# A change to a kernel

A Trainium2 kernel in Tile. Each change is traced through the code before it is run; then its result is given, and at the end why.

## The inputs

From the reference program:

~~~python
D_MODEL = 1024
BATCH = 1
SEQ = 256
DEPTH = 1
D_FF = 2816
A_HEADS = 8
A_HEAD_DIM = 64
A_WIDTH = A_HEADS * A_HEAD_DIM
MOBA_BLOCK = 256
MOBA_TOPK = 3
Q_CHUNK = 64
G_GROUPS = 8
G_CHUNK = 128
G_WIDTH = 512
G_GROUP_DIM = G_WIDTH // G_GROUPS
IN_WIDTH = 3 * A_WIDTH + 2 * G_WIDTH
N_BRANCHES = 2
EPS = 1e-6
kernel_name = "hybrid_moba_gmlp_macaron_block"
_drawn_inputs = setup_inputs
def setup_inputs(seed: int = 0) -> dict:
    key = jax.random.key(seed)
    ks = jax.random.split(key, 24)
    L, D = DEPTH, D_MODEL
    def w(k, shape, fan_in, mult=1.0):
        return jax.random.normal(k, shape, jnp.float32) * (mult * fan_in ** -0.5)
    def gain(k, shape):
        return 1.0 + 0.05 * jax.random.normal(k, shape, jnp.float32)
    def bias(k, shape, s=0.02):
        return s * jax.random.normal(k, shape, jnp.float32)
    return {
        "x": jax.random.normal(ks[0], (BATCH, SEQ, D), jnp.float32),
        "ffn1_norm": gain(ks[1], (L, D)),
        "ffn1_w_gate": w(ks[2], (L, D, D_FF), D),
        "ffn1_w_up": w(ks[3], (L, D, D_FF), D),
        "ffn1_w_down": w(ks[4], (L, D_FF, D), D_FF),
        "mix_norm": gain(ks[5], (L, D)),
        "w_in": w(ks[6], (L, D, IN_WIDTH), D),
        "gmlp_ln_g": gain(ks[7], (L, G_WIDTH)),
        "gmlp_ln_b": bias(ks[8], (L, G_WIDTH)),
        "gmlp_w_s": w(ks[9], (L, G_GROUPS, G_CHUNK, G_CHUNK), G_CHUNK, 0.5),
        "gmlp_b_s": 1.0 + bias(ks[10], (L, G_GROUPS, G_CHUNK), 0.05),
        "w_branch_attn": w(ks[11], (L, A_WIDTH, D), A_WIDTH),
        "w_branch_gmlp": w(ks[12], (L, G_WIDTH, D), G_WIDTH),
        "w_gate": w(ks[13], (L, D, N_BRANCHES * D), D),
        "b_gate": bias(ks[14], (L, N_BRANCHES * D)),
        "w_out": w(ks[15], (L, D, D), D),
        "ffn2_norm": gain(ks[16], (L, D)),
        "ffn2_w_gate": w(ks[17], (L, D, D_FF), D),
        "ffn2_w_up": w(ks[18], (L, D, D_FF), D),
        "ffn2_w_down": w(ks[19], (L, D_FF, D), D_FF),
        "final_norm": gain(ks[20], (D,)),
    }
def setup_inputs(seed=0):
    import zlib
    import numpy as np
    out = dict(_drawn_inputs(seed))
    spreads = {}
    factors = {'gmlp_ln_g': 8.0,
     'gmlp_ln_b': 34.678,
     'gmlp_b_s': 3.592,
     'b_gate': 8.0,
     'ffn2_norm': 3.061}
    for name, (base, spread) in spreads.items():
        noise = np.random.default_rng([zlib.crc32(name.encode()), seed]).standard_normal(out[name].shape)
        drawn = base * np.exp(spread * noise) if base else spread * noise
        out[name] = __import__('jax').numpy.asarray(drawn.astype(out[name].dtype))
    for name, factor in factors.items():
        out[name] = (out[name] * factor).astype(out[name].dtype)
    return out
~~~

## The kernel

This version passes the check below.

~~~python
from contextlib import ExitStack
import numpy as np
import concourse.bass as bass
import concourse.tile as tile
from concourse import mybir
from concourse._compat import with_exitstack
from concourse.masks import make_identity
F32 = mybir.dt.float32
F32R = mybir.dt.float32r
BF16 = mybir.dt.bfloat16
AF = mybir.ActivationFunctionType
ALU = mybir.AluOpType
AX = mybir.AxisListType
PSUM = bass.MemoryType.PSUM
P = 128
D = 1024
S = 256
NT = S // P
DFF = 2816
KB = D // P
FB = DFF // P
HEADS = 8
HD = 64
AW = HEADS * HD
GG = 8
GW = 512
EPS = 1e-6
UC = 256
RING = 5
RAW = 3
LOOK = 3
STAGED = 4
WARM = 14
CUTS0 = (0, 1, 2, 4, 6, 8)
CUTS1 = (0, 2, 4, 8)
@with_exitstack
def block_kernel(ctx, tc, t, out):
    nc = tc.nc
    consts = ctx.enter_context(tc.tile_pool(name="consts", bufs=1))
    rawp = ctx.enter_context(tc.tile_pool(name="rawp", bufs=RAW))
    wp = ctx.enter_context(tc.tile_pool(name="wp", bufs=RING))
    act = ctx.enter_context(tc.tile_pool(name="act", bufs=1))
    tmp = ctx.enter_context(tc.tile_pool(name="tmp", bufs=2))
    small = ctx.enter_context(tc.tile_pool(name="small", bufs=4))
    psum = ctx.enter_context(tc.tile_pool(name="psum", bufs=8, space=PSUM))
    def bank(name):
        return psum.tile([P, 512], F32, tag="ps", name=name)
    h = act.tile([P, NT, D], F32, tag="h", name="h")
    def norm_gain(ap, name):
        gb = consts.tile([P, ap.shape[-1]], F32, tag="gain", name=name)
        nc.sync.dma_start(gb, ap.to_broadcast([P, ap.shape[-1]]))
        return gb
    x0 = consts.tile([P, KB + S], F32, name="x0")
    nc.sync.dma_start(x0, t["xT"][:, :KB + S])
    ident = consts.tile([P, P], F32, name="ident")
    make_identity(nc, ident)
    nhalf = consts.tile([P, 1], F32, name="nhalf")
    nc.vector.memset(nhalf, -0.5)
    eps = consts.tile([P, 1], F32, name="eps")
    nc.vector.memset(eps, EPS)
    warm = small.tile([P, 1], F32, tag="warm", name="warm", bufs=1)
    nc.scalar.activation(warm, nhalf, AF.Silu)
    zeros = small.tile([P, S], BF16, tag="zeros", name="zeros", bufs=1)
    nc.vector.memset(zeros, 0.0)
    wps = bank("warm")
    for i in range(WARM):
        nc.tensor.matmul(wps[:, :S], zeros[:, :P], zeros, start=True, stop=True)
    units = []
    def add_units(name, n):
        first = len(units)
        units.extend((name, i) for i in range(n))
        return first
    NF = DFF // UC
    f1 = len(units)
    for u in range(NF):
        add_one = [("f1g", u), ("f1u", u)]
        units.extend(add_one)
    f1d = add_units("f1d", FB // 2)
    mv = add_units("v", 2)
    mgv = add_units("gv", 2)
    mq = add_units("qk", 4)
    mu = add_units("u", 2)
    mg = add_units("gate", 8)
    mb = len(units)
    for i in range(2):
        units.extend([("ba", i), ("bg", i)])
    mo = add_units("out", 4)
    f2 = len(units)
    for u in range(NF):
        units.extend([("f2g", u), ("f2u", u)])
    f2d = add_units("f2d", FB // 2)
    parts = {}
    loaded = [0]
    staging = [act.tile([P, FB, S], F32, tag=f"aT{p}", name=f"stage{p}") for p in "hl"]
    def stage(i, k, n):
        return staging[i // 2][:, i % 2 * KB + k:i % 2 * KB + k + n, :]
    def load_to(n, before=None):
        while loaded[0] < min(n, len(units)):
            i = loaded[0]
            loaded[0] += 1
            name, u = units[i]
            src = t[name][u]
            a, b = src.shape[1:]
            wh = wp.tile([P, a, b], F32R, tag="wh", name=f"wh{i}")
            wl = wp.tile([P, a, b], F32R, tag="wl", name=f"wl{i}")
            cuts = CUTS0 if i == 0 else CUTS1 if i == 1 else (0, a // 2, a)
            for k, end in zip(cuts, cuts[1:]):
                step = end - k
                if before:
                    before(k, step)
                raw = (stage(i, k, step) if i < STAGED else
                       rawp.tile([P, step, b], F32, tag="raw", name=f"raw{i}_{k}"))
                nc.sync.dma_start(raw, src[:, k:k + step, :])
                split(wh[:, k:k + step, :], wl[:, k:k + step, :], raw)
            parts[i] = wh, wl
    def unit(i):
        load_to(i + 1 + LOOK)
        return parts[i]
    def mm3(ps, st, mv_, first, last):
        (sh, sl), (mh, ml) = st, mv_
        nc.tensor.matmul(ps, sh, mh, start=first, stop=False)
        nc.tensor.matmul(ps, sh, ml, start=False, stop=False)
        nc.tensor.matmul(ps, sl, mh, start=False, stop=last)
    def split(hi, lo, src):
        nc.scalar.copy(hi, src)
        nc.vector.tensor_sub(lo, src, hi.bitcast(F32))
    def alloc_T(name, tags):
        return [tuple(act.tile([P, 4, S], F32R, tag=f"{tag}{p}", name=f"{name}{c}{p}") for p in "hl")
                for c, tag in enumerate(tags)]
    def block_of(nT, k):
        return nT[k // 4][0][:, k % 4, :], nT[k // 4][1][:, k % 4, :]
    def put_T(nT, src, j, half):
        ps = bank(f"tr{j}{half}")
        for b in range(4):
            nc.tensor.transpose(ps[:, b * P:(b + 1) * P], src[:, b * P:(b + 1) * P], ident)
        tk = slice(j * P, (j + 1) * P)
        split(nT[half][0][:, :, tk], nT[half][1][:, :, tk], ps.rearrange("p (b t) -> p b t", b=4))
    def gained(hh, gain, j, half):
        sl = slice(half * 512, half * 512 + 512)
        hg = tmp.tile([P, 512], F32, tag="hg", name=f"hg{j}{half}")
        nc.vector.tensor_mul(hg, hh[:, j, sl], gain[:, sl])
        return hg
    sums = {}
    def square_sum(hh, j, hf, name):
        if hf == 0:
            sums[name, j] = small.tile([P, 2], F32, tag="ss", name=f"ss{name}{j}")
        sq = tmp.tile([P, 512], BF16, tag="sq", name=f"sq{name}{j}{hf}", bufs=1)
        nc.scalar.activation(sq, hh[:, j, hf * 512:(hf + 1) * 512], AF.Square,
                             accum_out=sums[name, j][:, hf:hf + 1])
    def rstd_of(j, name):
        ss = sums.pop((name, j))
        ms = small.tile([P, 1], F32, tag="ms", name=f"ms{name}{j}")
        nc.vector.tensor_add(ms, ss[:, 0:1], ss[:, 1:2])
        nc.vector.tensor_scalar(ms, ms, 1.0 / D, EPS, op0=ALU.mult, op1=ALU.add)
        r = small.tile([P, 1], F32, tag="rstd", name=f"rstd{name}{j}")
        nc.gpsimd.tensor_tensor(r, ms, nhalf, op=ALU.pow)
        return r
    def rows_of(rs, name):
        ps = bank(f"rows{name}")
        for j in range(NT):
            nc.tensor.transpose(ps[:, j * P:(j + 1) * P], rs[j].to_broadcast([P, P]), ident)
        r = small.tile([P, S], F32, tag="rows", name=f"rowsb{name}", bufs=2)
        nc.scalar.copy(r, ps[:, :S])
        return r
    def by_weights(ps, i, nT, blk, kb=KB, k0=0, cols=None):
        wh, wl = unit(i)
        c = slice(blk * P, (blk + 1) * P)
        for k in range(kb):
            mm3(ps, (wh[:, k, c], wl[:, k, c]), block_of(nT, k0 + k), k == 0, k == kb - 1)
    def by_tokens(ps, i, nT, j):
        wh, wl = unit(i)
        tk = slice(j * P, (j + 1) * P)
        for k in range(KB):
            mm3(ps, tuple(p[:, tk] for p in block_of(nT, k)), (wh[:, k, :], wl[:, k, :]), k == 0, k == KB - 1)
    HALVES = ((0, 512), (512, 512))
    def down(i0, n_units, part_of, scale, hh, name, done, put=None, following=(), cuts=(HALVES, HALVES)):
        acc = {(j, c0): bank(f"acc{name}{j}{c0}") for j in range(NT) for c0, n in cuts[j]}
        K = 2 * n_units
        def part(i, kk, j, c0, n):
            wh, wl = unit(i0 + i)
            tk = slice(j * P, (j + 1) * P)
            k = 2 * i + kk
            c = slice(c0, c0 + n)
            mm3(acc[j, c0][:, :n], tuple(p[:, tk] for p in part_of(k)), (wh[:, kk, c], wl[:, kk, c]),
                k == 0, k == K - 1)
        for i in range(n_units - 2):
            for kk in range(2):
                for j in range(NT):
                    for c0, n in cuts[j]:
                        part(i, kk, j, c0, n)
        for j in range(NT):
            for hf, (c0, n) in enumerate(cuts[j]):
                for i in range(n_units - 2, n_units):
                    for kk in range(2):
                        part(i, kk, j, c0, n)
                sl = slice(c0, c0 + n)
                nc.vector.scalar_tensor_tensor(hh[:, j, sl], acc[j, c0][:, :n],
                                               scale, hh[:, j, sl], op0=ALU.mult, op1=ALU.add)
                done(hh, j, hf)
                if put and j == 1:
                    if hf == 0:
                        put(0, 0)
                        put(0, 1)
                    else:
                        for q in range(2):
                            put(1, q)
                            following[q]()
    def ffn_alloc(name):
        aT = (act.tile([P, FB, S], F32R, tag="aTh", name=f"{name}h"),
              act.tile([P, FB, S], F32R, tag="aTl", name=f"{name}l"))
        return aT, lambda k: (aT[0][:, k, :], aT[1][:, k, :])
    def gate_up(aT, ps, rows, name, f):
        gu = tmp.tile([P, 2, S], F32, tag="gu", name=f"gu{name}{f}")
        nc.vector.tensor_mul(gu, ps.rearrange("p (two t) -> p two t", two=2),
                             rows[:, None, :].to_broadcast([P, 2, S]))
        sg = tmp.tile([P, S], F32, tag="s", name=f"sg{name}{f}")
        nc.scalar.activation(sg, gu[:, 0, :], AF.Silu)
        a = tmp.tile([P, S], F32, tag="a", name=f"a{name}{f}")
        nc.vector.tensor_mul(a, sg, gu[:, 1, :])
        split(aT[0][:, f, :], aT[1][:, f, :], a)
    def ffn_blocks(i0, aT, nT, rows, name, fs):
        for f in fs:
            ps = bank(f"{name}gu{f}")
            by_weights(ps[:, :S], i0 + 2 * (f // 2), nT, f % 2)
            by_weights(ps[:, S:], i0 + 2 * (f // 2) + 1, nT, f % 2)
            gate_up(aT, ps, rows, name, f)
    nT = alloc_T("n1", ("nA", "nB"))
    xT = [act.tile([P, 4, S], F32, tag=f"nC{p}", name=f"xT{p}") for p in "hl"]
    def load_x(k, n):
        k0 = k % 4
        hi, lo = (p[:, k0:k0 + n, :] for p in nT[k // 4])
        if k:
            xk = xT[k // 4][:, k0:k0 + n, :]
            c = KB + k * S
            nc.sync.dma_start(xk, t["xT"][:, c:c + n * S].rearrange("p (k t) -> p k t", k=n))
        else:
            xk = x0[:, None, KB:]
        for q in range(n):
            g = x0[:, k + q:k + q + 1]
            nc.scalar.activation(hi[:, q, :], xk[:, q, :], AF.Identity, scale=g)
            nc.vector.scalar_tensor_tensor(lo[:, q, :], xk[:, q, :], g, hi[:, q, :].bitcast(F32),
                                           op0=ALU.mult, op1=ALU.subtract)
    load_to(1, load_x)
    load_to(STAGED)
    for j in range(NT):
        nc.sync.dma_start(h[:, j, :], t["x"][j * P:(j + 1) * P, :])
    aT, aT_block = ffn_alloc("f1")
    first = [bank(f"f1gu{f}") for f in range(4)]
    for i in range(4):
        wh, wl = unit(f1 + i)
        for k in range(KB):
            for b in range(2):
                c = slice(b * P, (b + 1) * P)
                mm3(first[i // 2 * 2 + b][:, i % 2 * S:(i % 2 + 1) * S], (wh[:, k, c], wl[:, k, c]),
                    block_of(nT, k), k == 0, k == KB - 1)
    rs = []
    for j in range(NT):
        for hf in range(2):
            square_sum(h, j, hf, "1")
        rs.append(rstd_of(j, "1"))
    rows = rows_of(rs, "1")
    for f, ps in enumerate(first):
        gate_up(aT, ps, rows, "f1", f)
    ffn_blocks(f1, aT, nT, rows, "f1", range(4, FB))
    gain2 = norm_gain(t["mix_norm"], "gain2")
    bgate = consts.tile([P, 2 * KB], F32, name="bgate")
    nc.sync.dma_start(bgate, t["b_gate"])
    bs = consts.tile([P, GG // 2, P], F32, name="bs")
    for two in range(2):
        nc.sync.dma_start(bs[two * HD:(two + 1) * HD],
                            t["b_s"][two:two + 1].to_broadcast([HD, GG // 2, P]))
    wsT = consts.tile([P, GG, P], F32, name="wsT")
    nc.sync.dma_start(wsT, t["w_sT"])
    nc.gpsimd.affine_select(out=wsT, in_=wsT, compare_op=ALU.is_ge, fill=0.0, base=0,
                            pattern=[[0, GG], [1, P]], channel_multiplier=-1)
    mask = consts.tile([P, P], F32, name="mask")
    nc.gpsimd.memset(mask, 0.0)
    nc.gpsimd.affine_select(out=mask, in_=mask, compare_op=ALU.is_ge, fill=-3.0e38,
                            base=0, pattern=[[-1, P]], channel_multiplier=1)
    nT2 = alloc_T("n2", ("nA", "nB"))
    rs2 = {}
    def to_norm(nT, gain, rs, name):
        hg = {}
        def done(new, j, hf):
            hg[j, hf] = gained(new, gain, j, hf)
            square_sum(new, j, hf, name)
            if hf:
                rs[j] = rstd_of(j, name)
        return done, lambda j, hf: put_T(nT, hg.pop((j, hf)), j, hf)
    pv = [None, None]
    def value(j, u):
        if u == 0:
            pv[j] = bank(f"pv{j}")
        by_tokens(pv[j][:, u * UC:(u + 1) * UC], mv + u, nT2, j)
    done, put = to_norm(nT2, gain2, rs2, "2")
    down(f1d, FB // 2, aT_block, 0.5, h, "h1", done, put,
         (lambda: value(0, 0), lambda: value(0, 1)))
    gain3 = norm_gain(t["ffn2_norm"], "gain3")
    mix_a = act.tile([P, FB, S], F32, tag="aTh", name="mix_a")
    mix_b = act.tile([P, FB, S], F32, tag="aTl", name="mix_b")
    gates = mix_a[:, :2 * KB, :]
    gv = mix_a[:, 2 * KB:2 * KB + 4, :].rearrange("p (j a) t -> p j (a t)", j=NT)
    va = mix_b[:, 0:4, :].rearrange("p (j a) t -> p j (a t)", j=NT)
    uT = mix_b[:, 4:8, :]
    lng = mix_a[:, 20:22, :].rearrange("p a t -> p (a t)")
    lnb = mix_b[:, 20:22, :].rearrange("p a t -> p (a t)")
    nc.sync.dma_start(lng, t["ln_g"].to_broadcast([P, GW]))
    nc.sync.dma_start(lnb, t["ln_b"].to_broadcast([P, GW]))
    prob = [mix_b[:, 8:12, :].rearrange("p a (b n) -> p (a b) n", b=2), mix_b[:, 12:20, :]]
    for u in range(2):
        value(1, u)
    for j in range(NT):
        nc.vector.tensor_scalar(va[:, j, :], pv[j], rs2[j], None, op0=ALU.mult)
    pgv = [bank(f"pgv{j}") for j in range(NT)]
    for u in range(2):
        for j in range(NT):
            by_tokens(pgv[j][:, u * UC:(u + 1) * UC], mgv + u, nT2, j)
    rows2 = rows_of(rs2, "2")
    for j in range(NT):
        nc.scalar.activation(gv[:, j, :], pgv[j], AF.Gelu_apprx_tanh, scale=rs2[j])
    def layer_norm(j):
        st = small.tile([P, 6], F32, tag="st", name=f"st{j}")
        nc.vector.bn_stats(st, gv[:, j, :])
        mvr = small.tile([P, 2], F32, tag="mvr", name=f"mvr{j}")
        nc.vector.bn_aggr(mvr, st)
        ve = small.tile([P, 1], F32, tag="ve", name=f"ve{j}")
        nc.vector.tensor_scalar(ve, mvr[:, 1:2], EPS, None, op0=ALU.add)
        r = small.tile([P, 1], F32, tag="lnr", name=f"lnr{j}")
        nc.gpsimd.tensor_tensor(r, ve, nhalf, op=ALU.pow)
        nc.vector.tensor_scalar(gv[:, j, :], gv[:, j, :], mvr[:, 0:1], r, op0=ALU.subtract, op1=ALU.mult)
        nc.vector.tensor_mul(gv[:, j, :], gv[:, j, :], lng)
        nc.vector.tensor_add(gv[:, j, :], gv[:, j, :], lnb)
    qT = act.tile([P, HEADS // 2, S], F32, tag="nCh", name="qT")
    kT = act.tile([P, HEADS // 2, S], F32, tag="nCl", name="kT")
    for f in range(8):
        pq = bank(f"pq{f}")
        by_weights(pq[:, :S], mq + f // 2, nT2, f % 2)
        nc.vector.tensor_mul((qT if f < 4 else kT)[:, f % 4, :], pq[:, :S], rows2)
    for j in range(NT):
        layer_norm(j)
    for f in range(4):
        pu = bank(f"pu{f}")
        by_weights(pu[:, :S], mu + f // 2, nT2, f % 2)
        us = tmp.tile([P, S], F32, tag="us", name=f"uz{f}")
        nc.vector.tensor_mul(us, pu[:, :S], rows2)
        nc.scalar.activation(uT[:, f, :], us, AF.Gelu_apprx_tanh)
    for j in range(NT):
        n = (j + 1) * P
        per = 512 // n
        pr = prob[j]
        pr2 = pr.rearrange("p (a two) n -> p a two n", two=2)
        for a0 in range(0, HEADS // 2, per):
            pair = [bank(f"sc{j}{a0}{two}") for two in range(2)]
            for a in range(per):
                for two in range(2):
                    r = slice(two * HD, (two + 1) * HD)
                    nc.tensor.matmul(pair[two][:, a * n:(a + 1) * n], qT[r, a0 + a, j * P:(j + 1) * P],
                                     kT[r, a0 + a, :n], start=True, stop=True)
            for two in range(2):
                ps = pair[two].rearrange("p (a n) -> p a n", a=per)
                to = pr2[:, a0:a0 + per, two, :]
                if j:
                    nc.scalar.copy(to[:, :, :n - P], ps[:, :, :n - P])
                nc.vector.tensor_add(to[:, :, n - P:], ps[:, :, n - P:],
                                     mask[:, None, :].to_broadcast([P, per, P]))
        mx = small.tile([P, HEADS], F32, tag="mx", name=f"mx{j}")
        nc.vector.tensor_reduce(mx, pr, axis=AX.X, op=ALU.max)
        nm = small.tile([P, HEADS], F32, tag="nm", name=f"nm{j}")
        nc.vector.tensor_scalar(nm, mx, -(HD ** -0.5), None, op0=ALU.mult)
        sm = small.tile([P, HEADS], F32, tag="sm", name=f"sm{j}")
        for hd in range(HEADS):
            nc.scalar.activation(pr[:, hd, :], pr[:, hd, :], AF.Exp, bias=nm[:, hd:hd + 1],
                                 scale=HD ** -0.5, accum_out=sm[:, hd:hd + 1])
        ri = small.tile([P, HEADS], F32, tag="ri", name=f"ri{j}")
        nc.vector.reciprocal(ri, sm)
        for hd in range(HEADS):
            nc.vector.tensor_scalar(pr[:, hd, :], pr[:, hd, :], ri[:, hd:hd + 1], None, op0=ALU.mult)
    def gate_block(f):
        pg = bank(f"pgate{f}")
        by_weights(pg[:, :S], mg + f // 2, nT2, f % 2)
        gz = tmp.tile([P, S], F32, tag="s", name=f"gz{f}")
        nc.vector.tensor_mul(gz, pg[:, :S], rows2)
        nc.scalar.activation(gates[:, f, :], gz, AF.Sigmoid, bias=bgate[:, f:f + 1])
    aoT, gmT = alloc_T("ag", ("nC", "nD"))
    def turn(hp):
        pk0, pk1 = bank(f"pk0{hp}"), bank(f"pk1{hp}")
        for a in range(2):
            hd = 2 * hp + a
            nc.tensor.transpose(pk0[:, a * S:a * S + P], prob[0][:, hd, :], ident)
            nc.tensor.transpose(pk0[:, a * S + P:a * S + S], prob[1][:, hd, :P], ident)
            nc.tensor.transpose(pk1[:, a * P:a * P + P], prob[1][:, hd, P:], ident)
        t0 = tmp.tile([P, 512], F32, tag="hg", name=f"pT0{hp}")
        nc.scalar.copy(t0, pk0)
        t1 = tmp.tile([P, S], F32, tag="a", name=f"pT1{hp}")
        nc.vector.tensor_copy(t1, pk1[:, :S])
        return t0, t1
    def attend(hp, t0, t1):
        po = bank(f"po{hp}")
        for a in range(2):
            hd = 2 * hp + a
            r = slice(a * HD, (a + 1) * HD)
            nc.tensor.matmul(po[r, :S], va[:, 0, hd * HD:(hd + 1) * HD], t0[:, a * S:(a + 1) * S],
                             start=True, stop=False)
            nc.tensor.matmul(po[r, P:S], va[:, 1, hd * HD:(hd + 1) * HD], t1[:, a * P:(a + 1) * P],
                             start=False, stop=True)
        split(aoT[0][:, hp, :], aoT[1][:, hp, :], po[:, :S])
    def spatial(gp):
        ps = bank(f"mix{gp}")
        for j in range(NT):
            for a in range(2):
                g = 2 * gp + a
                nc.tensor.matmul(ps[a * HD:(a + 1) * HD, j * P:(j + 1) * P],
                                 gv[:, j, g * HD:(g + 1) * HD], wsT[:, g, :], start=True, stop=True)
        m = tmp.tile([P, NT, P], F32, tag="s", name=f"mixb{gp}")
        nc.vector.tensor_add(m, ps[:, :S].rearrange("p (j i) -> p j i", j=NT),
                             bs[:, gp:gp + 1, :].to_broadcast([P, NT, P]))
        m2 = tmp.tile([P, S], F32, tag="us", name=f"gm{gp}")
        nc.vector.tensor_mul(m2, m.rearrange("p j i -> p (j i)"), uT[:, gp, :])
        split(gmT[0][:, gp, :], gmT[1][:, gp, :], m2)
    for f in range(2 * KB):
        if f >= 7 and f % 2 == 1 and f < 15:
            turned = turn((f - 7) // 2)
        gate_block(f)
        if f >= 8 and f % 2 == 0:
            attend(f // 2 - 4, *turned)
        if f % 2 == 1 and f < 8:
            spatial(f // 2)
    mT = alloc_T("mg", ("nA", "nB"))
    for f in range(KB):
        i = mb + 2 * (f // 4)
        pa, pg = bank(f"pa{f}"), bank(f"pgm{f}")
        by_weights(pa[:, :S], i, [aoT], f % 4, kb=4)
        by_weights(pg[:, :S], i + 1, [gmT], f % 4, kb=4)
        m0 = tmp.tile([P, S], F32, tag="s", name=f"m0{f}")
        nc.vector.tensor_mul(m0, pa[:, :S], gates[:, f, :])
        m1 = tmp.tile([P, S], F32, tag="us", name=f"m1{f}")
        nc.vector.tensor_mul(m1, pg[:, :S], gates[:, KB + f, :])
        m2 = tmp.tile([P, S], F32, tag="a", name=f"m2{f}")
        nc.vector.tensor_add(m2, m0, m1)
        split(*block_of(mT, f), m2)
    nT3 = alloc_T("n3", ("nC", "nD"))
    rs3 = {}
    pgu = [[None, None], [None, None]]
    def first_columns(j, i):
        pgu[j][i] = bank(f"f2{'gu'[i]}{j}")
        by_tokens(pgu[j][i][:, :UC], f2 + i, nT3, j)
    done, put = to_norm(nT3, gain3, rs3, "3")
    down(mo, 4, lambda k: block_of(mT, k), 1.0, h, "h2", done, put,
         (lambda: first_columns(0, 0), lambda: first_columns(0, 1)))
    gain4 = norm_gain(t["final_norm"], "gain4")
    aT, aT_block = ffn_alloc("f2")
    for i in range(2):
        first_columns(1, i)
    rows = rows_of(rs3, "3")
    a0 = []
    for j in range(NT):
        s = tmp.tile([P, UC], F32, tag="s", name=f"s{j}")
        nc.scalar.activation(s, pgu[j][0][:, :UC], AF.Silu, scale=rs3[j])
        a0.append(tmp.tile([P, UC], F32, tag="us", name=f"a0{j}"))
        nc.vector.scalar_tensor_tensor(a0[j], pgu[j][1][:, :UC], rs3[j], s, op0=ALU.mult, op1=ALU.mult)
    ffn_blocks(f2, aT, nT3, rows, "f2", [2])
    for j in range(NT):
        pt = bank(f"f2t{j}")
        for b in range(2):
            nc.tensor.transpose(pt[:, b * P:(b + 1) * P], a0[j][:, b * P:(b + 1) * P], ident)
        tk = slice(j * P, (j + 1) * P)
        split(aT[0][:, 0:2, tk], aT[1][:, 0:2, tk], pt[:, :UC].rearrange("p (b t) -> p b t", b=2))
    ffn_blocks(f2, aT, nT3, rows, "f2", range(3, FB))
    last_cuts = (HALVES, ((0, 512), (512, 256), (768, 256)))
    ms, o = {}, {}
    def done3(new, j, i):
        c0, n = last_cuts[j][i]
        sl = slice(c0, c0 + n)
        if i == 0:
            o[j] = act.tile([P, D], F32, tag=f"n{'CD'[j]}h", name=f"o{j}")
        ss = small.tile([P, 1], F32, tag="ss", name=f"ss4{j}{i}")
        sq = tmp.tile([P, 512], BF16, tag="sq", name=f"sq4{j}{i}", bufs=1)
        nc.scalar.activation(sq[:, :n], new[:, j, sl], AF.Square, scale=D ** -0.5, accum_out=ss)
        nc.vector.tensor_mul(o[j][:, sl], new[:, j, sl], gain4[:, sl])
        m = small.tile([P, 1], F32, tag="ms", name=f"ms4{j}{i}")
        nc.gpsimd.tensor_add(m, ss, ms[j] if i else eps)
        ms[j] = m
        if c0 + n < D:
            return
        r = small.tile([P, 1], F32, tag="rstd", name=f"rstd4{j}")
        nc.gpsimd.tensor_tensor(r, m, nhalf, op=ALU.pow)
        y, rows = o[j], slice(j * P, (j + 1) * P)
        if j == 0:
            nc.scalar.activation(y[:, :512], y[:, :512], AF.Copy, scale=r)
            nc.gpsimd.tensor_mul(y[:, 512:], y[:, 512:], r.to_broadcast([P, 512]))
        else:
            nc.vector.tensor_scalar(y[:, :256], y[:, :256], r, None, op0=ALU.mult)
            nc.scalar.activation(y[:, 256:512], y[:, 256:512], AF.Copy, scale=r)
            nc.vector.tensor_scalar(y[:, 512:], y[:, 512:], r, None, op0=ALU.mult)
        nc.sync.dma_start(out[rows, :512], y[:, :512])
        nc.sync.dma_start(out[rows, 512:], y[:, 512:])
    down(f2d, FB // 2, aT_block, 0.5, h, "h3", done3, cuts=last_cuts)
def _packed(inputs):
    def cols(w, k, c):
        kk, n = w.shape
        return w.reshape(kk // P, P, n // c, c).transpose(2, 1, 0, 3)
    def rows(w):
        kk, n = w.shape
        return w.reshape(kk // (2 * P), 2, P, n).transpose(0, 2, 1, 3)
    a = {k: np.asarray(v) for k, v in inputs.items()}
    w_in = a["w_in"][0]
    got = {
        "x": a["x"][0],
        "xT": np.concatenate([a["ffn1_norm"][0].reshape(KB, P).T,
                              a["x"][0].reshape(S, KB, P).transpose(2, 1, 0).reshape(P, -1)], 1),
        "f1g": cols(a["ffn1_w_gate"][0], D, UC), "f1u": cols(a["ffn1_w_up"][0], D, UC),
        "f1d": rows(a["ffn1_w_down"][0]),
        "f2g": cols(a["ffn2_w_gate"][0], D, UC), "f2u": cols(a["ffn2_w_up"][0], D, UC),
        "f2d": rows(a["ffn2_w_down"][0]),
        "qk": cols(w_in[:, :2 * AW], D, UC), "v": cols(w_in[:, 2 * AW:3 * AW], D, UC),
        "u": cols(w_in[:, 3 * AW:3 * AW + GW], D, UC), "gv": cols(w_in[:, 3 * AW + GW:], D, UC),
        "gate": cols(a["w_gate"][0], D, UC),
        "ba": cols(a["w_branch_attn"][0], AW, 512), "bg": cols(a["w_branch_gmlp"][0], GW, 512),
        "out": rows(a["w_out"][0]),
        "mix_norm": a["mix_norm"], "ffn2_norm": a["ffn2_norm"],
        "final_norm": a["final_norm"][None],
        "ln_g": a["gmlp_ln_g"], "ln_b": a["gmlp_ln_b"],
        "b_gate": a["b_gate"][0].reshape(2 * KB, P).T,
        "b_s": a["gmlp_b_s"][0].reshape(GG // 2, 2, P).transpose(1, 0, 2),
        "w_sT": a["gmlp_w_s"][0].transpose(2, 0, 1),
    }
    return {k: np.ascontiguousarray(v) for k, v in got.items()}
def kernel(**inputs):
    import concourse.bacc as bacc
    from concourse.bass_utils import run_bass_kernel_spmd
    nc = bacc.Bacc("TRN2", target_bir_lowering=False, num_devices=1)
    arrays, t = {}, {}
    for name, a in _packed(inputs).items():
        arrays[f"in_{name}"] = a
        t[name] = nc.dram_tensor(f"in_{name}", a.shape, mybir.dt.from_np(a.dtype), kind="ExternalInput").ap()
    out = nc.dram_tensor("out_dram", (S, D), F32, kind="ExternalOutput").ap()
    with tile.TileContext(nc) as tc:
        with tc.manual_schedule(engines={mybir.EngineType.PE, mybir.EngineType.SP}):
            block_kernel(tc, t, out)
    r = run_bass_kernel_spmd(nc, [arrays], core_ids=[0])
    return r.results[0]["out_dram"].reshape(1, S, D)
~~~

## The check

Each version is built for the chip and then run in the instruction-level simulator with its race detector on. The run must end, and the outputs must be finite and agree with the reference within bounds. A version can fail by a data race, a semaphore race, a deadlock, NaN or inf, wrong values, a read of memory that it has not written, or a refusal by the build. The simulator fills memory that was never written with NaN and refuses most reads of bytes that still belong to an earlier tile. Tile gives a tile its slot at its first write; tiles of one tag take their slots in the order in which the code first writes them, while other ready work may be reordered; a deadlock over slots is found when the kernel is built.

## Change 1, to the kernel above

~~~diff
--- before.py
+++ after.py
@@ -101,8 +101,7 @@
             name, u = units[i]
             src = t[name][u]
             a, b = src.shape[1:]
-            wh = wp.tile([P, a, b], F32R, tag="wh", name=f"wh{i}")
-            wl = wp.tile([P, a, b], F32R, tag="wl", name=f"wl{i}")
+            w = wp.tile([P, a, 2, b], F32R, tag="w", name=f"w{i}")
             cuts = CUTS0 if i == 0 else CUTS1 if i == 1 else (0, a // 2, a)
             for k, end in zip(cuts, cuts[1:]):
                 step = end - k
@@ -111,30 +110,46 @@
                 raw = (stage(i, k, step) if i < STAGED else
                        rawp.tile([P, step, b], F32, tag="raw", name=f"raw{i}_{k}"))
                 nc.sync.dma_start(raw, src[:, k:k + step, :])
-                split(wh[:, k:k + step, :], wl[:, k:k + step, :], raw)
-            parts[i] = wh, wl
+                split(w[:, k:k + step, 0, :], w[:, k:k + step, 1, :], raw)
+            parts[i] = w
     def unit(i):
         load_to(i + 1 + LOOK)
         return parts[i]
+    def mm_side(ps, st, both, first, last):
+        sh, sl = st
+        n = both.shape[-1]
+        m = both.rearrange("p two n -> p (two n)")
+        def low():
+            nc.tensor.matmul(ps[:, n:], sl, both[:, 0, :], start=False, stop=False)
+        if last:
+            low()
+        nc.tensor.matmul(ps, sh, m, start=first, stop=last)
+        if not last:
+            low()
     def mm3(ps, st, mv_, first, last):
         (sh, sl), (mh, ml) = st, mv_
         nc.tensor.matmul(ps, sh, mh, start=first, stop=False)
         nc.tensor.matmul(ps, sh, ml, start=False, stop=False)
         nc.tensor.matmul(ps, sl, mh, start=False, stop=last)
+    def collect(to, ps):
+        lo = tmp.tile([P, S], F32, tag="lo", name="lo")
+        nc.scalar.copy(lo, ps[:, S:])
+        nc.vector.tensor_add(to, ps[:, :S], lo)
     def split(hi, lo, src):
         nc.scalar.copy(hi, src)
         nc.vector.tensor_sub(lo, src, hi.bitcast(F32))
     def alloc_T(name, tags):
-        return [tuple(act.tile([P, 4, S], F32R, tag=f"{tag}{p}", name=f"{name}{c}{p}") for p in "hl")
-                for c, tag in enumerate(tags)]
+        return [act.tile([P, 4, 2, S], F32R, tag=tag, name=f"{name}{c}") for c, tag in enumerate(tags)]
+    def both_of(nT, k):
+        return nT[k // 4][:, k % 4]
     def block_of(nT, k):
-        return nT[k // 4][0][:, k % 4, :], nT[k // 4][1][:, k % 4, :]
+        return both_of(nT, k)[:, 0, :], both_of(nT, k)[:, 1, :]
     def put_T(nT, src, j, half):
         ps = bank(f"tr{j}{half}")
         for b in range(4):
             nc.tensor.transpose(ps[:, b * P:(b + 1) * P], src[:, b * P:(b + 1) * P], ident)
         tk = slice(j * P, (j + 1) * P)
-        split(nT[half][0][:, :, tk], nT[half][1][:, :, tk], ps.rearrange("p (b t) -> p b t", b=4))
+        split(nT[half][:, :, 0, tk], nT[half][:, :, 1, tk], ps.rearrange("p (b t) -> p b t", b=4))
     def gained(hh, gain, j, half):
         sl = slice(half * 512, half * 512 + 512)
         hg = tmp.tile([P, 512], F32, tag="hg", name=f"hg{j}{half}")
@@ -162,26 +177,28 @@
         r = small.tile([P, S], F32, tag="rows", name=f"rowsb{name}", bufs=2)
         nc.scalar.copy(r, ps[:, :S])
         return r
-    def by_weights(ps, i, nT, blk, kb=KB, k0=0, cols=None):
-        wh, wl = unit(i)
+    def by_weights(name, i, nT, blk, kb=KB):
+        ps, w = bank(name), unit(i)
         c = slice(blk * P, (blk + 1) * P)
         for k in range(kb):
-            mm3(ps, (wh[:, k, c], wl[:, k, c]), block_of(nT, k0 + k), k == 0, k == kb - 1)
-    def by_tokens(ps, i, nT, j):
-        wh, wl = unit(i)
+            mm_side(ps, (w[:, k, 0, c], w[:, k, 1, c]), both_of(nT, k), k == 0, k == kb - 1)
+        return ps
+    def by_tokens(name, i, nT, j):
+        ps, w = bank(name), unit(i)
         tk = slice(j * P, (j + 1) * P)
         for k in range(KB):
-            mm3(ps, tuple(p[:, tk] for p in block_of(nT, k)), (wh[:, k, :], wl[:, k, :]), k == 0, k == KB - 1)
+            mm_side(ps, tuple(p[:, tk] for p in block_of(nT, k)), w[:, k], k == 0, k == KB - 1)
+        return ps
     HALVES = ((0, 512), (512, 512))
     def down(i0, n_units, part_of, scale, hh, name, done, put=None, following=(), cuts=(HALVES, HALVES)):
         acc = {(j, c0): bank(f"acc{name}{j}{c0}") for j in range(NT) for c0, n in cuts[j]}
         K = 2 * n_units
         def part(i, kk, j, c0, n):
-            wh, wl = unit(i0 + i)
+            w = unit(i0 + i)
             tk = slice(j * P, (j + 1) * P)
             k = 2 * i + kk
             c = slice(c0, c0 + n)
-            mm3(acc[j, c0][:, :n], tuple(p[:, tk] for p in part_of(k)), (wh[:, kk, c], wl[:, kk, c]),
+            mm3(acc[j, c0][:, :n], tuple(p[:, tk] for p in part_of(k)), (w[:, kk, 0, c], w[:, kk, 1, c]),
                 k == 0, k == K - 1)
         for i in range(n_units - 2):
             for kk in range(2):
@@ -209,10 +226,8 @@
         aT = (act.tile([P, FB, S], F32R, tag="aTh", name=f"{name}h"),
               act.tile([P, FB, S], F32R, tag="aTl", name=f"{name}l"))
         return aT, lambda k: (aT[0][:, k, :], aT[1][:, k, :])
-    def gate_up(aT, ps, rows, name, f):
-        gu = tmp.tile([P, 2, S], F32, tag="gu", name=f"gu{name}{f}")
-        nc.vector.tensor_mul(gu, ps.rearrange("p (two t) -> p two t", two=2),
-                             rows[:, None, :].to_broadcast([P, 2, S]))
+    def gate_up(aT, gu, rows, name, f):
+        nc.vector.tensor_mul(gu, gu, rows[:, None, :].to_broadcast([P, 2, S]))
         sg = tmp.tile([P, S], F32, tag="s", name=f"sg{name}{f}")
         nc.scalar.activation(sg, gu[:, 0, :], AF.Silu)
         a = tmp.tile([P, S], F32, tag="a", name=f"a{name}{f}")
@@ -220,47 +235,48 @@
         split(aT[0][:, f, :], aT[1][:, f, :], a)
     def ffn_blocks(i0, aT, nT, rows, name, fs):
         for f in fs:
-            ps = bank(f"{name}gu{f}")
-            by_weights(ps[:, :S], i0 + 2 * (f // 2), nT, f % 2)
-            by_weights(ps[:, S:], i0 + 2 * (f // 2) + 1, nT, f % 2)
-            gate_up(aT, ps, rows, name, f)
+            gu = tmp.tile([P, 2, S], F32, tag="gu", name=f"gu{name}{f}")
+            for i in range(2):
+                collect(gu[:, i, :], by_weights(f"{name}{'gu'[i]}{f}", i0 + 2 * (f // 2) + i, nT, f % 2))
+            gate_up(aT, gu, rows, name, f)
     nT = alloc_T("n1", ("nA", "nB"))
-    xT = [act.tile([P, 4, S], F32, tag=f"nC{p}", name=f"xT{p}") for p in "hl"]
+    xT = act.tile([P, KB, S], F32, tag="nC", name="xT")
     def load_x(k, n):
-        k0 = k % 4
-        hi, lo = (p[:, k0:k0 + n, :] for p in nT[k // 4])
         if k:
-            xk = xT[k // 4][:, k0:k0 + n, :]
+            xk = xT[:, k:k + n, :]
             c = KB + k * S
             nc.sync.dma_start(xk, t["xT"][:, c:c + n * S].rearrange("p (k t) -> p k t", k=n))
         else:
             xk = x0[:, None, KB:]
         for q in range(n):
             g = x0[:, k + q:k + q + 1]
-            nc.scalar.activation(hi[:, q, :], xk[:, q, :], AF.Identity, scale=g)
-            nc.vector.scalar_tensor_tensor(lo[:, q, :], xk[:, q, :], g, hi[:, q, :].bitcast(F32),
+            hi, lo = block_of(nT, k + q)
+            nc.scalar.activation(hi, xk[:, q, :], AF.Identity, scale=g)
+            nc.vector.scalar_tensor_tensor(lo, xk[:, q, :], g, hi.bitcast(F32),
                                            op0=ALU.mult, op1=ALU.subtract)
     load_to(1, load_x)
     load_to(STAGED)
     for j in range(NT):
         nc.sync.dma_start(h[:, j, :], t["x"][j * P:(j + 1) * P, :])
     aT, aT_block = ffn_alloc("f1")
-    first = [bank(f"f1gu{f}") for f in range(4)]
+    first = act.tile([P, 4, 2, S], F32, tag="nD", name="first")
     for i in range(4):
-        wh, wl = unit(f1 + i)
+        w = unit(f1 + i)
+        ps = [bank(f"f1{'gu'[i % 2]}{i // 2 * 2 + b}") for b in range(2)]
         for k in range(KB):
             for b in range(2):
                 c = slice(b * P, (b + 1) * P)
-                mm3(first[i // 2 * 2 + b][:, i % 2 * S:(i % 2 + 1) * S], (wh[:, k, c], wl[:, k, c]),
-                    block_of(nT, k), k == 0, k == KB - 1)
+                mm_side(ps[b], (w[:, k, 0, c], w[:, k, 1, c]), both_of(nT, k), k == 0, k == KB - 1)
+        for b in range(2):
+            collect(first[:, i // 2 * 2 + b, i % 2, :], ps[b])
     rs = []
     for j in range(NT):
         for hf in range(2):
             square_sum(h, j, hf, "1")
         rs.append(rstd_of(j, "1"))
     rows = rows_of(rs, "1")
-    for f, ps in enumerate(first):
-        gate_up(aT, ps, rows, "f1", f)
+    for f in range(4):
+        gate_up(aT, first[:, f], rows, "f1", f)
     ffn_blocks(f1, aT, nT, rows, "f1", range(4, FB))
     gain2 = norm_gain(t["mix_norm"], "gain2")
     bgate = consts.tile([P, 2 * KB], F32, name="bgate")
@@ -287,11 +303,9 @@
             if hf:
                 rs[j] = rstd_of(j, name)
         return done, lambda j, hf: put_T(nT, hg.pop((j, hf)), j, hf)
-    pv = [None, None]
+    pv = {}
     def value(j, u):
-        if u == 0:
-            pv[j] = bank(f"pv{j}")
-        by_tokens(pv[j][:, u * UC:(u + 1) * UC], mv + u, nT2, j)
+        pv[j, u] = by_tokens(f"pv{j}{u}", mv + u, nT2, j)
     done, put = to_norm(nT2, gain2, rs2, "2")
     down(f1d, FB // 2, aT_block, 0.5, h, "h1", done, put,
          (lambda: value(0, 0), lambda: value(0, 1)))
@@ -309,15 +323,17 @@
     prob = [mix_b[:, 8:12, :].rearrange("p a (b n) -> p (a b) n", b=2), mix_b[:, 12:20, :]]
     for u in range(2):
         value(1, u)
-    for j in range(NT):
-        nc.vector.tensor_scalar(va[:, j, :], pv[j], rs2[j], None, op0=ALU.mult)
-    pgv = [bank(f"pgv{j}") for j in range(NT)]
+    for (j, u), ps in pv.items():
+        lo = tmp.tile([P, UC], F32, tag="lo", name=f"vl{j}{u}")
+        nc.scalar.activation(lo, ps[:, UC:], AF.Copy, scale=rs2[j])
+        nc.vector.scalar_tensor_tensor(va[:, j, u * UC:(u + 1) * UC], ps[:, :UC], rs2[j], lo,
+                                       op0=ALU.mult, op1=ALU.add)
     for u in range(2):
         for j in range(NT):
-            by_tokens(pgv[j][:, u * UC:(u + 1) * UC], mgv + u, nT2, j)
+            collect(gv[:, j, u * UC:(u + 1) * UC], by_tokens(f"pgv{j}{u}", mgv + u, nT2, j))
     rows2 = rows_of(rs2, "2")
     for j in range(NT):
-        nc.scalar.activation(gv[:, j, :], pgv[j], AF.Gelu_apprx_tanh, scale=rs2[j])
+        nc.scalar.activation(gv[:, j, :], gv[:, j, :], AF.Gelu_apprx_tanh, scale=rs2[j])
     def layer_norm(j):
         st = small.tile([P, 6], F32, tag="st", name=f"st{j}")
         nc.vector.bn_stats(st, gv[:, j, :])
@@ -330,19 +346,17 @@
         nc.vector.tensor_scalar(gv[:, j, :], gv[:, j, :], mvr[:, 0:1], r, op0=ALU.subtract, op1=ALU.mult)
         nc.vector.tensor_mul(gv[:, j, :], gv[:, j, :], lng)
         nc.vector.tensor_add(gv[:, j, :], gv[:, j, :], lnb)
-    qT = act.tile([P, HEADS // 2, S], F32, tag="nCh", name="qT")
-    kT = act.tile([P, HEADS // 2, S], F32, tag="nCl", name="kT")
+    qk = act.tile([P, 2 * (HEADS // 2), S], F32, tag="nC", name="qk")
+    qT, kT = qk[:, :4], qk[:, 4:]
     for f in range(8):
-        pq = bank(f"pq{f}")
-        by_weights(pq[:, :S], mq + f // 2, nT2, f % 2)
-        nc.vector.tensor_mul((qT if f < 4 else kT)[:, f % 4, :], pq[:, :S], rows2)
+        collect(qk[:, f, :], by_weights(f"pq{f}", mq + f // 2, nT2, f % 2))
+        nc.vector.tensor_mul(qk[:, f, :], qk[:, f, :], rows2)
     for j in range(NT):
         layer_norm(j)
     for f in range(4):
-        pu = bank(f"pu{f}")
-        by_weights(pu[:, :S], mu + f // 2, nT2, f % 2)
         us = tmp.tile([P, S], F32, tag="us", name=f"uz{f}")
-        nc.vector.tensor_mul(us, pu[:, :S], rows2)
+        collect(us, by_weights(f"pu{f}", mu + f // 2, nT2, f % 2))
+        nc.vector.tensor_mul(us, us, rows2)
         nc.scalar.activation(uT[:, f, :], us, AF.Gelu_apprx_tanh)
     for j in range(NT):
         n = (j + 1) * P
@@ -376,10 +390,9 @@
         for hd in range(HEADS):
             nc.vector.tensor_scalar(pr[:, hd, :], pr[:, hd, :], ri[:, hd:hd + 1], None, op0=ALU.mult)
     def gate_block(f):
-        pg = bank(f"pgate{f}")
-        by_weights(pg[:, :S], mg + f // 2, nT2, f % 2)
         gz = tmp.tile([P, S], F32, tag="s", name=f"gz{f}")
-        nc.vector.tensor_mul(gz, pg[:, :S], rows2)
+        collect(gz, by_weights(f"pgate{f}", mg + f // 2, nT2, f % 2))
+        nc.vector.tensor_mul(gz, gz, rows2)
         nc.scalar.activation(gates[:, f, :], gz, AF.Sigmoid, bias=bgate[:, f:f + 1])
     aoT, gmT = alloc_T("ag", ("nC", "nD"))
     def turn(hp):
@@ -403,7 +416,7 @@
                              start=True, stop=False)
             nc.tensor.matmul(po[r, P:S], va[:, 1, hd * HD:(hd + 1) * HD], t1[:, a * P:(a + 1) * P],
                              start=False, stop=True)
-        split(aoT[0][:, hp, :], aoT[1][:, hp, :], po[:, :S])
+        split(aoT[:, hp, 0, :], aoT[:, hp, 1, :], po[:, :S])
     def spatial(gp):
         ps = bank(f"mix{gp}")
         for j in range(NT):
@@ -416,7 +429,7 @@
                              bs[:, gp:gp + 1, :].to_broadcast([P, NT, P]))
         m2 = tmp.tile([P, S], F32, tag="us", name=f"gm{gp}")
         nc.vector.tensor_mul(m2, m.rearrange("p j i -> p (j i)"), uT[:, gp, :])
-        split(gmT[0][:, gp, :], gmT[1][:, gp, :], m2)
+        split(gmT[:, gp, 0, :], gmT[:, gp, 1, :], m2)
     for f in range(2 * KB):
         if f >= 7 and f % 2 == 1 and f < 15:
             turned = turn((f - 7) // 2)
@@ -428,22 +441,22 @@
     mT = alloc_T("mg", ("nA", "nB"))
     for f in range(KB):
         i = mb + 2 * (f // 4)
-        pa, pg = bank(f"pa{f}"), bank(f"pgm{f}")
-        by_weights(pa[:, :S], i, [aoT], f % 4, kb=4)
-        by_weights(pg[:, :S], i + 1, [gmT], f % 4, kb=4)
         m0 = tmp.tile([P, S], F32, tag="s", name=f"m0{f}")
-        nc.vector.tensor_mul(m0, pa[:, :S], gates[:, f, :])
         m1 = tmp.tile([P, S], F32, tag="us", name=f"m1{f}")
-        nc.vector.tensor_mul(m1, pg[:, :S], gates[:, KB + f, :])
+        collect(m0, by_weights(f"pa{f}", i, [aoT], f % 4, kb=4))
+        nc.vector.tensor_mul(m0, m0, gates[:, f, :])
+        collect(m1, by_weights(f"pgm{f}", i + 1, [gmT], f % 4, kb=4))
+        nc.vector.tensor_mul(m1, m1, gates[:, KB + f, :])
         m2 = tmp.tile([P, S], F32, tag="a", name=f"m2{f}")
         nc.vector.tensor_add(m2, m0, m1)
         split(*block_of(mT, f), m2)
     nT3 = alloc_T("n3", ("nC", "nD"))
     rs3 = {}
-    pgu = [[None, None], [None, None]]
+    gu0 = {}
     def first_columns(j, i):
-        pgu[j][i] = bank(f"f2{'gu'[i]}{j}")
-        by_tokens(pgu[j][i][:, :UC], f2 + i, nT3, j)
+        if i == 0:
+            gu0[j] = tmp.tile([P, 2, UC], F32, tag="gu", name=f"f2gu0{j}")
+        collect(gu0[j][:, i, :], by_tokens(f"f2{'gu'[i]}{j}", f2 + i, nT3, j))
     done, put = to_norm(nT3, gain3, rs3, "3")
     down(mo, 4, lambda k: block_of(mT, k), 1.0, h, "h2", done, put,
          (lambda: first_columns(0, 0), lambda: first_columns(0, 1)))
@@ -455,9 +468,9 @@
     a0 = []
     for j in range(NT):
         s = tmp.tile([P, UC], F32, tag="s", name=f"s{j}")
-        nc.scalar.activation(s, pgu[j][0][:, :UC], AF.Silu, scale=rs3[j])
+        nc.scalar.activation(s, gu0[j][:, 0, :], AF.Silu, scale=rs3[j])
         a0.append(tmp.tile([P, UC], F32, tag="us", name=f"a0{j}"))
-        nc.vector.scalar_tensor_tensor(a0[j], pgu[j][1][:, :UC], rs3[j], s, op0=ALU.mult, op1=ALU.mult)
+        nc.vector.scalar_tensor_tensor(a0[j], gu0[j][:, 1, :], rs3[j], s, op0=ALU.mult, op1=ALU.mult)
     ffn_blocks(f2, aT, nT3, rows, "f2", [2])
     for j in range(NT):
         pt = bank(f"f2t{j}")
@@ -472,7 +485,7 @@
         c0, n = last_cuts[j][i]
         sl = slice(c0, c0 + n)
         if i == 0:
-            o[j] = act.tile([P, D], F32, tag=f"n{'CD'[j]}h", name=f"o{j}")
+            o[j] = act.tile([P, 2 * D], F32, tag=f"n{'CD'[j]}", name=f"o{j}")
         ss = small.tile([P, 1], F32, tag="ss", name=f"ss4{j}{i}")
         sq = tmp.tile([P, 512], BF16, tag="sq", name=f"sq4{j}{i}", bufs=1)
         nc.scalar.activation(sq[:, :n], new[:, j, sl], AF.Square, scale=D ** -0.5, accum_out=ss)
@@ -484,7 +497,7 @@
             return
         r = small.tile([P, 1], F32, tag="rstd", name=f"rstd4{j}")
         nc.gpsimd.tensor_tensor(r, m, nhalf, op=ALU.pow)
-        y, rows = o[j], slice(j * P, (j + 1) * P)
+        y, rows = o[j][:, :D], slice(j * P, (j + 1) * P)
         if j == 0:
             nc.scalar.activation(y[:, :512], y[:, :512], AF.Copy, scale=r)
             nc.gpsimd.tensor_mul(y[:, 512:], y[:, 512:], r.to_broadcast([P, 512]))
~~~

### Trace

1. The hunks, in the diff's order.
   - `load_to`: tags `wh` and `wl` become one tag `w`, `[P, a, 2, b]` F32R.
   - `mm_side`: new; it fills a whole 512-column bank.
   - `collect`: new; it adds tag `lo`, `[P, S]` F32, in `tmp`.
   - `alloc_T`, `both_of`, `block_of`, `put_T`: tags `nAh`, `nAl` and so on become `nA` to `nD`, `[P, 4, 2, S]`.
   - `by_weights`, `by_tokens`: each takes its own bank and returns it.
   - `gate_up`, `ffn_blocks`: `gu` is filled by `collect`, then scaled in place.
   - `load_x`, `first`: `xT` takes tag `nC`; `first` leaves PSUM for tag `nD`.
   - `value`, `pgv`, `qk`, `us`, `gz`, `m0`, `m1`, `gu0`: each goes through `collect`, or through the inline pair with `lo`.
   - `done3`: `o[j]` is `[P, 2 * D]` on tags `nC` and `nD`.

2. `mm_side` arithmetic. `both` is `[P, 2, 256]` and is contiguous in its tile, so `p two n -> p (two n)` gives 512 columns. That is one bank of 512 fp32, the maximum for one matmul.
   - k=0: the wide matmul has `start=True` and writes hi·hi to columns 0..255 and hi·lo to 256..511. `low()` then adds lo·hi to `ps[:, 256:]`.
   - k=3: wide without start, then `low()`; both add.
   - k=7: `low()` goes first, then the wide matmul with `stop=True`.
   - Could `first` and `last` coincide, so that `low()` precedes the start? `kb` is 8 or 4, so they never do.
   - `ps[:, :S]` plus `ps[:, S:]` holds the same three products as `mm3`.

3. Two starts in one bank? Previously two groups shared a bank by halves. Now each call opens its own bank with one `start=True`. The Trainium skill says a first matmul clears the written-bits of the whole bank on the quadrants it writes; no second group is open there.

4. Operands of `collect`. `nc.scalar.copy(lo, ps[:, S:])` reads PSUM on ScalarE. `tensor_add(to, ps[:, :S], lo)` has one PSUM input and one SBUF input, which VectorE allows. The `va` form, `scalar_tensor_tensor(..., ps[:, :UC], rs2[j], lo, ...)`, also has one PSUM tensor. Both engines touch one bank, and Tile orders same-bank accesses of two engines.

5. Weight shapes. `f1g`: a=8, b=256, so `w` is 8·2·256·4 = 16384 B. `f1d`: 2·2·1024·4 = 16384 B. `ba`: 4·2·512·4 = 16384 B. With `RING = 5` this is 81920 B, the same as 2·8192·5 before. For `ba`, `w[:, k, 0, c]` reaches column 512 at blk=3, inside the tile.

6. The n-tags. `[P, 4, 2, 256]` F32R is 8192 B. `xT` is 8·256·4 = 8192, `first` 4·2·256·4 = 8192, `qk` 8192, `o[j]` 2048·4 = 8192. Four tags give 32768 B, equal to the eight 4096 B tags before.

7. Does the new `lo` tag still fit? It is 256·4 = 1024 B in two buffers, 2048 B more, and nothing else shrinks. All pools are entered on `ctx` and live together. The sum per partition, small tiles rounded up to 32 B:
   - `consts`: gain 4096, x0 264·4 = 1056, ident 512, nhalf 32, eps 32, bgate 64, bs 2048, wsT 4096, mask 512; together 12448.
   - `rawp`: 4·256·4 = 4096, times `RAW = 3`: 12288.
   - `wp`: 81920.
   - `act`: h 8192, aTh and aTl 2·22528 = 45056, n-tags 32768; together 86016.
   - `tmp`: hg 2·2048, gu 2·2048, s, a and us 3·2·1024, sq 1024, which is 15360; with lo 17408.
   - `small`: warm 32, zeros 512, rows 2·1024, and eleven tags (ss, ms, rstd, st, mvr, ve, lnr, mx, nm, sm, ri) 11·4·32 = 1408; together 4000.
   - Total after: 12448 + 12288 + 81920 + 86016 + 17408 + 4000 = 214080 B. Total before: 212032 B.

8. The limit. By the Trainium skill's SBUF page, trn2 has 224 KiB active per partition less 16 KiB of DMA-descriptor scratch, about 208 KiB: 229376 − 16384 = 212992 B. The version before fits with 960 B spare. The version after is 1088 B over.

9. Could the rounding to 32 B be what tips it? Unrounded, the eleven small tags hold 8+4+4+24+8+4+4+32+32+32+32 = 184 B, times 4 = 736, which saves 672. `nhalf`, `eps` and `warm` save 84 more. That leaves 213324 B, still 332 B over. Without rounding the result is the same.

10. Does any tag of `tmp` disappear? `gu` is still used by `ffn_blocks` and `gu0`; `us` by `uz`, `gm`, `m1`, `a0`; `a` by `gate_up`, `m2`, `pT1`; `s` by `sg`, `gz`, `mixb`; `hg` by `gained` and `turn`; `sq` by `square_sum` and `done3`. All keep their sizes.

11. Remaining places, briefly.
   - PSUM around `down("h1")`: four `acc`, the `tr` banks and `pv00`, `pv01`; `acc` of j=0 is free after its `scalar_tensor_tensor`. `pv` then holds four of eight banks until `va` is formed, and `pgv` can use the other four.
   - `gu0`: two `gu` tiles, each last read by `a0`, ahead of `ffn_blocks(..., [2])`.
   - `qk` on `nC` is read by the score matmuls, issued before `attend` first writes `aoT`. `first` on `nD` is read by `gate_up` long before `gmT`.
   - `o[j]` writes and reads only `[:, :D]`, so its unused upper half is never read.
   - `rs2[j]` is set in `done` before `va` reads it.

12. Weighing. Arithmetic, banks and tag order all hold. The one fault is space: `lo` adds 2048 B where 960 B remained, and it is met when the pools are laid out, before any instruction runs. The remaining doubt is that the usable figure is stated as approximate. The forecast is a build refusal for lack of SBUF space.

Verdict before the run: the build refuses it (chance of passing: 14 in 100).

### Result

The version was refused by the build.

~~~text
ValueError: Not enough space for pool "small" with 3.90625 kb per partition, max_allocated=0 in MemoryType.SB. There was 2.6875 kb per partition left
  Pool allocated at kernel.py:44
  line 552, in kernel: block_kernel(tc, t, out)
~~~

## Trying a fix

Steps 7 and 8 found this. The message's 3.90625 kb is the 4000 B of `small`; only 2.6875 kb, 2752 B, was left, so 1248 B are missing, 160 more than counted. The 2048 B of `lo` must go; one buffer fewer saves too little.

~~~diff
--- before.py
+++ after.py
@@ -133,7 +133,6 @@
         nc.tensor.matmul(ps, sl, mh, start=False, stop=last)
     def collect(to, ps):
-        lo = tmp.tile([P, S], F32, tag="lo", name="lo")
-        nc.scalar.copy(lo, ps[:, S:])
-        nc.vector.tensor_add(to, ps[:, :S], lo)
+        nc.scalar.copy(to, ps[:, S:])
+        nc.vector.tensor_add(to, ps[:, :S], to)
     def split(hi, lo, src):
         nc.scalar.copy(hi, src)
@@ -325,8 +324,7 @@
         value(1, u)
     for (j, u), ps in pv.items():
-        lo = tmp.tile([P, UC], F32, tag="lo", name=f"vl{j}{u}")
-        nc.scalar.activation(lo, ps[:, UC:], AF.Copy, scale=rs2[j])
-        nc.vector.scalar_tensor_tensor(va[:, j, u * UC:(u + 1) * UC], ps[:, :UC], rs2[j], lo,
-                                       op0=ALU.mult, op1=ALU.add)
+        to = va[:, j, u * UC:(u + 1) * UC]
+        nc.scalar.activation(to, ps[:, UC:], AF.Copy, scale=rs2[j])
+        nc.vector.scalar_tensor_tensor(to, ps[:, :UC], rs2[j], to, op0=ALU.mult, op1=ALU.add)
     for u in range(2):
         for j in range(NT):
~~~

Without `lo` the total returns to 212032 B, the passing version's, and `small` has 4800 B for its 4000 B. Each sum now starts in its own destination: ScalarE writes the low half there and VectorE adds the high half in place, element by element, with one PSUM input. The destinations are all F32 in SBUF and Tile orders the pair. The remaining risk is a fault elsewhere in change 1 that the refusal hid, such as in slot order or the wide matmul. Chance of passing: 87 in 100.

The patched version passed the check.

The pass confirms that the pools fit and that the in-place sums agree within bounds; it does not show either rewritten place alone, and the patched version was not run on a chip. The patch cures the fault and gives up the separate buffer: the low half now waits for its destination's slot. "The 2048 B of `lo` must go" is false: 1248 B were missing, and `bufs=1` on both `lo` and `rows` would free 2048 B.

## Why change 1 failed

The deciding rule is that each pool must fit in the bytes per partition that the pools entered before it leave. It comes from the message; the Trainium skill's SBUF page gives the size as about 208 KiB. The pools before `small` take 210080 B, so the room is 212832 B. Before the change no `lo` existed and 800 B were free, which protected these lines.

On a chip. The build refuses this version, so no program exists and nothing reaches a chip.

The trace in hindsight. The forecast was right. Step 7 decided it, with the new `lo` tag and the sum by pools. The margins in later steps are off by 160 B, because the room is 212832 B and not 212992 B. Step 8, "960 B spare": the true figure is 800; "1088 B over": 1248. Step 9, "still 332 B over": 213324 − 212832 = 492. Step 12 repeats the 960 B. The direction holds in each. The result settles the doubt over the approximate limit. The patched version showed no second fault behind the refusal.

To carry over. When a change adds a tag to a pool, enlarges one or raises its `bufs`, in a kernel that nearly fills SBUF, add up every pool in bytes with its `bufs` and compare the growth with what was free, since the exact limit can lie slightly below 208 KiB.
